# A change to a kernel

A Trainium2 kernel in raw Bass. Each change is traced through the code before it is run; then its result is given, and at the end why.

## The inputs

From the reference program:

~~~python
D_MODEL = 1024
BATCH = 1
SEQ = 2048
DEPTH = 1
D_LRU = D_MODEL // 2
D_CM = D_MODEL - D_LRU
D_MIX = D_LRU + D_CM
LRU_HEADS = 8
LRU_HEAD_DIM = D_LRU // LRU_HEADS
CM_GROUPS = 8
CONV_SHORT = 4
CONV_LONG = 31
LRU_C = 8.0
D_FF = ((8 * D_MODEL + 3 * 256 - 1) // (3 * 256)) * 256
D_IN = 2 * D_LRU + 2 * D_CM
EPS = 1e-6
kernel_name = "hymba_style_rglru_conformer_hybrid"
_drawn_inputs = setup_inputs
def setup_inputs(seed: int = 0) -> dict:
    key = jax.random.key(seed)
    ks = jax.random.split(key, 24)
    f32 = jnp.float32
    def nrm(k, shape, fan_in, scale=1.0):
        return jax.random.normal(k, shape, f32) * (scale * fan_in ** -0.5)
    def gain(k, shape):
        return 1.0 + 0.05 * jax.random.normal(k, shape, f32)
    def bias(k, shape):
        return 0.02 * jax.random.normal(k, shape, f32)
    u = jax.random.uniform(ks[9], (DEPTH, D_LRU), f32, 0.9, 0.999)
    a0 = u ** (1.0 / LRU_C)
    lru_lambda = jnp.log(a0) - jnp.log1p(-a0)
    return {
        "x": jax.random.normal(ks[0], (BATCH, SEQ, D_MODEL), f32),
        "norm_mix": gain(ks[1], (DEPTH, D_MODEL)),
        "w_in": nrm(ks[2], (DEPTH, D_MODEL, D_IN), D_MODEL),
        "conv4_w": nrm(ks[3], (DEPTH, CONV_SHORT, D_LRU), CONV_SHORT),
        "conv4_b": bias(ks[4], (DEPTH, D_LRU)),
        "gate_a_w": nrm(ks[5], (DEPTH, LRU_HEADS, LRU_HEAD_DIM, LRU_HEAD_DIM), LRU_HEAD_DIM),
        "gate_a_b": bias(ks[6], (DEPTH, D_LRU)),
        "gate_x_w": nrm(ks[7], (DEPTH, LRU_HEADS, LRU_HEAD_DIM, LRU_HEAD_DIM), LRU_HEAD_DIM),
        "gate_x_b": bias(ks[8], (DEPTH, D_LRU)),
        "lru_lambda": lru_lambda,
        "dw31_w": nrm(ks[10], (DEPTH, CONV_LONG, D_CM), CONV_LONG),
        "dw31_b": bias(ks[11], (DEPTH, D_CM)),
        "cm_ln_g": gain(ks[12], (DEPTH, D_CM)),
        "cm_ln_b": bias(ks[13], (DEPTH, D_CM)),
        "out_norm_lru": gain(ks[14], (DEPTH, D_LRU)),
        "out_norm_cm": gain(ks[15], (DEPTH, D_CM)),
        "w_out": nrm(ks[16], (DEPTH, D_MIX, D_MODEL), D_MIX, 0.5),
        "norm_ffn": gain(ks[17], (DEPTH, D_MODEL)),
        "w_gate": nrm(ks[18], (DEPTH, D_MODEL, D_FF), D_MODEL),
        "w_up": nrm(ks[19], (DEPTH, D_MODEL, D_FF), D_MODEL),
        "w_down": nrm(ks[20], (DEPTH, D_FF, D_MODEL), D_FF, 0.5),
        "norm_final": gain(ks[21], (D_MODEL,)),
    }
def setup_inputs(seed=0):
    import zlib
    import numpy as np
    out = dict(_drawn_inputs(seed))
    spreads = {}
    factors = {'gate_a_b': 8.0,
     'gate_x_b': 8.0,
     'dw31_b': 4.316,
     'cm_ln_g': 2.988,
     'cm_ln_b': 8.0,
     'out_norm_lru': 4.092,
     'out_norm_cm': 3.473,
     'norm_ffn': 3.088}
    for name, (base, spread) in spreads.items():
        noise = np.random.default_rng([zlib.crc32(name.encode()), seed]).standard_normal(out[name].shape)
        drawn = base * np.exp(spread * noise) if base else spread * noise
        out[name] = __import__('jax').numpy.asarray(drawn.astype(out[name].dtype))
    for name, factor in factors.items():
        out[name] = (out[name] * factor).astype(out[name].dtype)
    return out
~~~

## The kernel

This version passes the check below. Parts that the changes do not touch are left out, as marked.

~~~python
from contextlib import ExitStack
import concourse.bass as bass
from concourse import mybir
ALU = mybir.AluOpType
ACT = mybir.ActivationFunctionType
F32 = mybir.dt.float32
F32R = mybir.dt.float32r
BF16 = mybir.dt.bfloat16
P = 128
TILE = 512
KIB = 1024
EPS = 1e-6
LRU_C = 8.0
SCRATCH = 1024
def hybrid_block(nc, x, norm_mix, w_in, conv4_w, conv4_b, gate_a_w, gate_a_b, gate_x_w, gate_x_b,
                 lru_lambda, dw31_w, dw31_b, cm_ln_g, cm_ln_b, out_norm_lru, out_norm_cm,
                 w_out, norm_ffn, w_gate, w_up, w_down, norm_final, out):
    S, D = x.shape[1], x.shape[2]
    CH = conv4_b.shape[1]
    NJ = CH // P
    KD = D // P
    KH = KD // 2
    F = w_gate.shape[2]
    TAPS4, TAPS31 = conv4_w.shape[1], dw31_w.shape[1]
    HALF = 2 * TILE
    NH = S // HALF
    NS = HALF // TILE
    NT = S // P
    TPH = HALF // P
    UNITS = NH * NJ
    PPAIRS = 2 * UNITS
# ... lines 32 to 37 stand in the diff
    outr = out.rearrange("a (t p) d -> (a t) p d", p=P)
    w_in_r = w_in.rearrange("a (k p) n -> p (a k) n", p=P)
# ... lines 40 to 43 left out
    R_DW, R_DWB = 0, TAPS31
    R_C4 = R_DWB + 1
    R_C4B = R_C4 + TAPS4
    R_BA, R_BX, R_LAM, R_LNG, R_LNB, R_ONL, R_ONC = range(R_C4B + 1, R_C4B + 8)
# ... lines 48 to 54 stand in the diff
    with ExitStack() as ctx:
        base = (nc.sbuf_base + 63) // 64 * 64
        def at(name, shape, dt, offset):
            return nc.alloc_sbuf_tensor_at(name, shape, dt, offset=base + offset)
        def sem(name):
            return ctx.enter_context(nc.semaphore(name))
        h_hi = at("h_hi", [P, KD, HALF], F32R, 0)
        h_lo = at("h_lo", [P, KD, HALF], F32R, 32 * KIB)
        wo_hi = at("wo_hi", [P, KD, D], F32R, 0)
        wo_lo = at("wo_lo", [P, KD, D], F32R, 32 * KIB)
        a_lo = [at(f"a_lo{n}", [P, KH, TILE], F32R, (64 + 8 * n) * KIB) for n in range(7)]
        a_raw = [at(f"a_raw{n}", [P, KH, TILE], F32, (64 + 8 * n) * KIB) for n in range(7)]
# ... lines 67 to 77 left out
        quad = at("quad", [P, 4, TILE], F32, 136 * KIB)
# ... lines 79 to 86 left out
        x2 = [at(f"x2_{t}", [P, D], F32, o * KIB) for t, o in enumerate(x2_at)]
        gfin = at("gfin", [P, D], F32, 200 * KIB)
        junk2 = at("junk2", [P, D], BF16, 214 * KIB)
        w_hi = [at(f"w_hi{s}", [P, 2, KD, P], F32R, (64 + 16 * s) * KIB) for s in range(2)]
        w_lo = [at(f"w_lo{s}", [P, 2, KD, P], F32R, (72 + 16 * s) * KIB) for s in range(2)]
# ... lines 92 to 94 left out
        c_lo = at("c_lo", [P, HALF], F32R, 116 * KIB)
        prod = [at(f"prod{n}", [P, HALF], F32, o * KIB) for n, o in enumerate((180, 112))]
# ... lines 97 to 103 stand in the diff
        sg = at("sg", [P, HALF], F32, 156 * KIB)
        dst = [at(f"dst{s}", [P, HALF], F32, (160 + 4 * s) * KIB) for s in range(2)]
        y_raw = [at(f"y_raw{n}", [P, KD, P], F32, o * KIB) for n, o in enumerate((90, 112, 144, 148, 156, 160))]
        y_hi = [at(f"y_hi{n}", [P, KD, P], F32R, int(o * KIB)) for n, o in enumerate((104, 120, 152, 160, 188.125, 128))]
        y_lo = [at(f"y_lo{n}", [P, KD, P], F32R, o * KIB) for n, o in enumerate((96, 124, 156, 164, 180, 132))]
        xt = [at(f"xt{s}", [P, D], F32, o * KIB) for s, o in enumerate((168, 172, 176, 160, 164, 200, 208, 212))]
# ... lines 110 to 113 left out
        row = [at(f"row{n}", [P, D], F32, (168 + 4 * n) * KIB) for n in range(4)]
# ... lines 115 to 120 left out
        hn = [at(f"hn{s}", [P, D], F32, (208 + 4 * s) * KIB) for s in range(2)]
# ... lines 122 to 128 left out
        ident = small("ident", P)
# ... lines 130 to 155 left out
        SPP = len(CHUNKS)
# ... lines 157 to 175 left out
        ps = [ctx.enter_context(nc.psum_tensor(f"ps{b}", [P, TILE], F32)) for b in range(4)]
        acc = ctx.enter_context(nc.psum_tensor("acc", [P, HALF], F32))
        ps += [acc[:, 0:TILE], acc[:, TILE:HALF]]
        ps += [ctx.enter_context(nc.psum_tensor(f"ps{b}", [P, TILE], F32)) for b in (6, 7)]
        ps = [b[:, :] for b in ps]
# ... lines 181 to 200 left out
        s_wlo = sem("w_lo_ready")
# ... lines 202 to 231 left out
        s_nstd = sem("ln_std")
# ... lines 233 to 238 left out
        s_rsty = sem("rms_lru_read")
# ... lines 240 to 244 left out
        s_ylo = sem("y_lo_ready")
# ... lines 246 to 255 stand in the diff
        s_sum0 = sem("first_half_sums")
        s_ald = [sem(f"a_loaded{n}") for n in range(7)]
# ... lines 258 to 273 left out
        s_qld = sem("quad_loaded")
# ... lines 275 to 288 left out
        FIRST_APART = 1
# ... lines 290 to 301 left out
        DIRECT = (0, TPH // 2, TPH // 2 + 1)
        TURNED = {3: (0, 1), 4: (2, 3)}
# ... lines 304 to 324 left out
        def aux_x(g):
            return g if g < TPH else g + NS * (NJ - 1)
        def aux_g(u, st):
            return (TPH if u < NJ - 1 else NT) + NS * u + st
# ... lines 329 to 332 left out
        def yb(w):
            return 4 + w if w < 2 else (w + 1) % 2 if w < TPH else 2 + w % 2
        def from_sbuf(w):
# ... lines 336 to 341 stand in the diff
        def w_loaded(q):
            return s_w[q % 2], 32 * (q // 2 + 1) + (16 if q % 2 else -16)
        def turn_bank(g, b):
            return ps[6 + b] if g >= TPH or g % 2 == 0 else ps[2 + b] if g < TPH // 2 else ps[4 + b]
        def w_out_loaded(n):
            q = PPAIRS + n
# ... lines 348 to 353 left out
        def _(sp_):
# ... lines 355 to 357 left out
            def load_pair(q):
                u, which = divmod(q, 2)
                j = u % NJ
                if q >= 2:
                    sp_.wait_ge(s_wlo, FIRST_APART + q - 1)
# ... lines 363 to 383 left out
            sp_.dma_start(g_row[:, :], norm_mix.broadcast_to([P, D])).then_inc(s_gmix, 16)
            rows = [(dw31_w[0], R_DW, TAPS31), (dw31_b, R_DWB, 1), (conv4_w[0], R_C4, TAPS4), (conv4_b, R_C4B, 1),
# ... lines 386 to 410 left out
            def load_w_out(n):
                if n < 2:
                    sp_.wait_ge(s_wlo, FIRST_APART + PPAIRS + n - 1)
# ... lines 414 to 421 left out
            def load_y(w):
# ... lines 423 to 425 left out
                if w in DIRECT:
                    for half in (slice(0, NJ // 2), slice(NJ // 2, NJ)):
                        sp_.dma_start(y_raw[yb(w)][:, half], y_scr[half, :, cols].rearrange("j p s -> p j s")
# ... lines 429 to 431 left out
                sp_.dma_start(y_raw[yb(w)][:, NJ:KD], d_scr[:, :, cols].rearrange("j p s -> p j s")).then_inc(s_yl[w % 2], 16)
# ... lines 433 to 436 left out
            def store_x2(w):
                sp_.wait_ge(s_hn, w + 1)
# ... lines 439 to 449 stand in the diff
                lo, hi = (slice(0, KH), slice(KH, KD))
                if i is None:
# ... lines 452 to 454 left out
                for n, (k, c) in enumerate(((hi, 0), (lo, 0), (hi, 1), (lo, 1))):
                    sp_.dma_start(m_raw[b][:, n], source[:, k, cols[c]]).then_inc(s_mraw[b], 16)
            load_raw(2)
            load_raw(3)
            for u in range(UNITS):
# ... lines 460 to 467 left out
                elif u == UNITS - 1:
# ... lines 469 to 471 left out
                    sp_.wait_ge(s_pair[3], PPAIRS - 1)
# ... lines 473 to 495 left out
            sp_.wait_ge(s_wlo, FIRST_APART + PPAIRS + 3)
            sp_.dma_start(g_row[:, :], norm_ffn.broadcast_to([P, D])).then_inc(s_gmix, 16)
# ... lines 498 to 509 left out
            for w in range(NT):
# ... lines 511 to 522 left out
                if w == 4:
                    sp_.wait_ge(s_ylo, max(DIRECT) + 1)
# ... lines 525 to 529 left out
                for turned in TURNED.get(w, (w - 1,) if 5 <= w < NT - 1 else ()):
                    store_h2(turned)
                if 2 <= w < NT - 2:
# ... lines 533 to 543 stand in the diff
            load_matrix(1)
            for w in (NT - 2, NT - 1):
                sp_.wait_ge(s_outf[2], w + 1)
                sp_.wait_ge(s_outf[3], w + 1)
                sp_.dma_start(x2_scr[w], row[w % 4][:, :]).then_inc(s_x2st[w % 2], 16)
# ... lines 549 to 556 stand in the diff
                    sp_.dma_start(hs_scr[n, :, k], quad[:, source]).then_inc(s_qst, 16)
            def store_operand(m, h, i, at_step):
                step = FI * h + at_step
                source, done = {3: (gt[h][:, 0, 0:TILE], (s_fm, 3 * step + 1)), 4: (gt[h][:, 1, TILE:HALF], (s_fm, 3 * step + 3)),
# ... lines 561 to 563 left out
                sp_.wait_ge(*done)
                sp_.dma_start(f_scr[m, i, :, h].rearrange("a p s -> (a p) s") if not isinstance(i, int)
                              else f_scr[m, i, :, h], source).then_inc(s_fst[m - 1], 16)
# ... lines 567 to 574 left out
                    load_matrix(b, i + 1) if not isinstance(i, int) else load_matrix(2 * (i + 1) + b)
            for h in range(NH):
                for i in range(QUADS[-1] + 2 if h == 0 else 0):
# ... lines 578 to 584 stand in the diff
                        k = QUADS.index(i)
                        if k:
# ... lines 587 to 596 left out
                if h + 1 < NH:
                    next_matrices(h, FI - 1, FI - 1)
# ... lines 599 to 607 stand in the diff
            def load_step(j):
                p, k = STEPS[j]
                m, (c0, c1) = DOWN_ORDER[p], CHUNKS[k]
                if p == 0 or k == 0:
                    sp_.wait_ge(s_fst[m - 1], 16 * (NH * FI - (j < 3)))
                if j >= 2:
                    sp_.wait_ge(s_dlo, 2 * (j - 1))
                sp_.dma_start(f_raw[j % 2][:, 0:c1 - c0].rearrange("p c (h s) -> p c h s", h=NH),
                              f_scr[m, c0:c1].rearrange("c p h s -> p c h s")).then_inc(s_dld[j % 2], 16)
                for n, (r, dh) in enumerate(WD[m][:2]):
# ... lines 618 to 633 left out
            sp_.wait_ge(s_f21, NH * FI)
# ... lines 635 to 650 left out
            sp_.dma_start(outr[row_tile(NB - 1, 0)][:, TILE:D], last_row[:, TILE:D]).then_inc(s_ost, 16)
# ... lines 652 to 655 left out
        def _(pool):
            g = nc.gpsimd
            g.memset(ident[:, :], 0.0).then_inc(s_init, 1)
# ... lines 659 to 669 left out
            def split_lo(q):
                pool.wait_ge(s_whi, FIRST_APART + q + 1)
                g.tensor_tensor(w_lo[q % 2][:, :, :, :], w_raw[q % 2][:, :, :, :], f32(w_hi[q % 2][:, :, :, :]),
                                ALU.subtract).then_inc(s_wlo, 1)
# ... lines 674 to 676 left out
            for e in range(2):
# ... lines 678 to 680 left out
                g.tensor_tensor(w_lo[0][:, e], w_raw[0][:, e], f32(w_hi[0][:, e]), ALU.subtract).then_inc(s_wlo, 1)
# ... lines 682 to 722 left out
            def fold(m, what):
                into = ny[m] if what == "lru" else nsq[m]
                source = nd[m] if what == "mean" else into
                pool.wait_ge(*{"mean": (s_nld[m], 32), "lru": (s_sqy, m + 1), "var": (s_sq, m + 1),
                               "cm": (s_sq2, m + 1)}[what])
                g.tensor_tensor(into[:, 0:2], source[:, 0:2], source[:, 2:4], ALU.add).then_inc(s_fold, 1)
# ... lines 729 to 740 left out
            for u in range(UNITS):
# ... lines 742 to 754 left out
                if u == UNITS - 1:
                    pool.wait_ge(s_conv4, UNITS)
                    y_lo_part(0)
                    pool.wait_ge(s_wlo, FIRST_APART + PPAIRS + WOQ)
# ... lines 759 to 811 left out
            def hidden(m, i, n, h):
                c, st, source, what = ((0, 0, y2s, "11"), (1, 0, u2s, "12"), (1, 1, p5s, "22"))[n]
                tile = gt[h][:, c, st * TILE:(st + 1) * TILE]
                pool.wait_ge(s_c, summed_quarter(m, what))
# ... lines 816 to 822 stand in the diff
                        continue
                    if waits:
                        pool.wait_ge(s_qs, 4 * k + waits)
                    g.tensor_tensor(quad[:, into], quad[:, x1], quad[:, x2_], op).then_inc(s_qs, 1)
            def gate_block(m, i, first=False, k=None, behind=None):
                if behind is None:
# ... lines 829 to 832 left out
                if k is not None:
# ... lines 834 to 881 left out
            pool.wait_ge(s_fsd, 2 * NH * FI)
# ... lines 883 to 888 left out
        def _(act):
# ... lines 890 to 895 left out
            def split_hi(q):
# ... lines 897 to 899 left out
                a.copy(w_hi[q % 2][:, :, :, :], w_raw[q % 2][:, :, :, :]).then_inc(s_whi, 1)
            def x_std(g):
                act.wait_ge(*x_loaded(g))
                step(a.activation(junk[:, :], xt[xb(g)][:, :], ACT.Square, accum_out=ssq[:, g:g + 1]))
                a.activation(rstd[:, g:g + 1], ssq[:, g:g + 1], ACT.Sqrt, bias=eps[:, 0:1], scale=1.0 / D).then_inc(s_std, 1)
            def x_hi(g):
                i = g % TPH
                for b in range(2):
                    act.wait_ge(s_aux_done[b], aux_x(g) + 1)
                    if g == TPH and b == 0:
                        act.wait_ge(s_pair[1], PPAIRS // NH)
                    if g == TPH + TPH // 2 and b == 0:
                        act.wait_ge(s_pair[3], PPAIRS // NH)
# ... lines 913 to 920 left out
            def norm_std(m, bank):
                act.wait_ge(s_var, m + 1)
                a.activation(nrs[m][:, :], ps[bank], ACT.Sqrt, bias=eps[:, 0:1]).then_inc(s_nstd, 1)
            def norm_rms_lru(m, bank):
                act.wait_ge(s_rm2, m + 1)
                a.activation(rms[:, 8 * m:8 * m + 8:2], ps[bank][:, 0:4], ACT.Sqrt, bias=eps[:, 0:1]).then_inc(s_rsty, 1)
# ... lines 927 to 941 stand in the diff
                s = u % 2
                cols = slice(st * TILE, (st + 1) * TILE)
                done = 2 * u + (1 if first else 2)
                act.wait_ge(s_pair[2 * st], done)
                if first:
# ... lines 947 to 949 left out
                    a.copy(glu[s][:, PAD31 + st * TILE:PAD31 + (st + 1) * TILE], ps[2 * st]).then_inc(s_free[2 * st], 1)
                else:
                    if st == 0 and u >= 1:
                        act.wait_ge(s_prod, (TAPS4 - 1) * u)
                    a.copy(xl[:, PAD4 + st * TILE:PAD4 + (st + 1) * TILE], ps[2 * st]).then_inc(s_free[2 * st], 1)
# ... lines 955 to 967 left out
                act.wait_ge(s_pair[2 * st + 1], done)
                if first:
                    if u >= 1:
                        act.wait_ge(s_glu, (NS + 1) * (u - 1) + st + 1)
                    a.activation(sg[:, cols], ps[2 * st + 1], ACT.Sigmoid).then_inc(s_free[2 * st + 1], 1)
                else:
                    if st == 0 and u >= 2:
                        act.wait_ge(s_yst[s], 16 * (u // 2))
                    a.activation(gel[s][:, cols], ps[2 * st + 1], ACT.Gelu_apprx_tanh).then_inc(s_free[2 * st + 1], 1)
# ... lines 977 to 1001 left out
            def gates(u, tiles=range(NS)):
                j = u % NJ
                for st in tiles:
# ... lines 1005 to 1008 left out
                    a.activation(decay_of(u)[:, cols], ps[6], ACT.Sigmoid, bias=col(j, R_BA)).then_inc(s_rr, 1)
# ... lines 1010 to 1012 left out
                    a.activation(ib[:, cols], ps[7], ACT.Sigmoid, bias=col(j, R_BX)).then_inc(s_ir, 1)
# ... lines 1014 to 1031 left out
            def w_out_hi(n):
                act.wait_ge(*w_out_loaded(n))
                if n == 0:
                    act.wait_ge(s_pair[3], PPAIRS)
# ... lines 1036 to 1039 left out
            def c_split(u):
# ... lines 1041 to 1043 left out
                a.copy(c_hi[:, :], cv[u % 2][:, :]).then_inc(s_chi, 1)
            def y_split(w):
# ... lines 1046 to 1048 left out
                elif w == 1:
                    act.wait_ge(s_wlo, FIRST_APART + PPAIRS + 1)
# ... lines 1051 to 1054 left out
                if w in DIRECT:
# ... lines 1056 to 1058 left out
                    a.copy(y_hi[yb(w)][:, NJ:KD], late).then_inc(s_yhi, 1)
                else:
                    a.copy(y_hi[yb(w)][:, :, :], y_raw[yb(w)][:, :, :]).then_inc(s_yhi, 1)
# ... lines 1062 to 1080 left out
            a.copy(gw_hi[:, :, :, :], gw_raw[:, :, :, :]).then_inc(s_gws, 1)
# ... lines 1082 to 1131 left out
            y_split(2)
            gate_functions(UNITS - 1)
# ... lines 1134 to 1148 stand in the diff
                a.activation(rstd[:, w:w + 1], ssq[:, w:w + 1], ACT.Sqrt, bias=eps[:, 0:1], scale=1.0 / D
                             ).then_inc(s_std2, 1)
            def a_high(n):
                a.copy(a_hi[n][:, :, :], a_raw[n][:, :, :]).then_inc(s_ahi, 1)
            def raw_hi(m, b, count):
                act.wait_ge(s_mraw[b], 64 * count)
                a.copy(b_hi[b][:, :, :, :], m_raw[b][:, 0:3]).then_inc(s_mhi, 1)
            def sums_hi(m, b):
                act.wait_ge(s_t, 4 * m + 4)
                a.copy(t_hi[b][:, :, :, :], t_sum[b][:, :, :, :]).then_inc(s_mhi, 1)
            row_std(0)
            root(UNITS - 1)
            norm_rms_lru(1, 7)
            norm_std(1, 6)
# ... lines 1163 to 1170 stand in the diff
                    norm_rms_cm(1, 5)
# ... lines 1172 to 1180 stand in the diff
                        if m == 2:
                            norm_rms_lru(m, 4)
                    if w - first == 3:
                        norm_swish(m)
                    if w - first == 4:
                        norm_rms_cm(m, 5)
                if w == NT - 1:
                    act.wait_ge(s_sum0, 4)
                    act.wait_ge(s_out[1], NT)
                    a_high(2)
# ... lines 1191 to 1204 stand in the diff
            act.wait_ge(s_out[3], NT)
            BANK_Y, BANK_Z, BANK_X = ps[4], ps[0], (ps[5], ps[1])
# ... lines 1207 to 1216 left out
            def copy_y(m, i, b, first=False):
# ... lines 1218 to 1222 left out
                a.copy(y2s[:, :], BANK_Y).then_inc(s_copy, 1)
            def copy_p5(m, i, b, first=False):
# ... lines 1225 to 1227 left out
                elif not first:
                    act.wait_ge(s_fm, 3 * i)
                a.copy(p5s[:, :], BANK_Z).then_inc(s_copy, 1)
            def copy_u2(m, i, b, first=False):
# ... lines 1232 to 1234 left out
                elif not first:
# ... lines 1236 to 1242 stand in the diff
                    act.wait_ge(s_pr[6], m)
# ... lines 1244 to 1249 left out
                if starts is None:
# ... lines 1251 to 1265 stand in the diff
            def up_block(m, i, h, first=False, ends=None):
# ... lines 1267 to 1286 left out
            def chunks_hi(j, f_free=None, wd_free=None):
# ... lines 1288 to 1291 left out
                a.copy(f_hi[j % 3][:, 0:n], f_raw[j % 2][:, 0:n]).then_inc(s_dhi, 1)
# ... lines 1293 to 1296 left out
                a.copy(wd_hi[j % 3][:, 0:n], wd_raw[j % 2][:, 0, 0:n]).then_inc(s_dhi, 1)
# ... lines 1298 to 1325 left out
            a.activation(rms[:, 0:1], ssq[:, 0:1], ACT.Identity, bias=eps[:, 0:1], scale=1.0 / D).then_inc(s_std2, 1)
# ... lines 1327 to 1333 left out
            a.activation(last_row[:, TILE:D], last_row[:, TILE:D], ACT.Copy, scale=rstd[:, NT - 1:NT]).then_inc(s_std2, 1)
        @block.vector
        def _(dve):
# ... lines 1337 to 1359 left out
            def parameters():
                dve.wait_ge(s_part, 2)
                v.tensor_copy(par[:, :], ps[3][:, 0:NJ * NR]).then_inc(s_parc, 1)
# ... lines 1363 to 1416 left out
            def norm_inverse(m):
                dve.wait_ge(s_nstd, m + 1)
# ... lines 1419 to 1442 left out
            def w_out_lo(n):
                dve.wait_ge(s_whi, FIRST_APART + PPAIRS + n + 1)
# ... lines 1445 to 1449 left out
                ins.then_inc(s_wlo, 1)
# ... lines 1451 to 1516 left out
            def conv31(u):
# ... lines 1518 to 1521 left out
                done = {}
# ... lines 1523 to 1529 left out
                for n in range(EVENS):
# ... lines 1531 to 1539 left out
                    dve.wait_ge(s_dve, done["even"])
                    counted("even", v.scalar_tensor_tensor(out=even, in0=t[:, k:k + HALF:2], scalar=col(j, R_DW + k),
                                                           in1=even, op0=ALU.mult, op1=ALU.add))
                    if k + 1 < TAPS31:
                        dve.wait_ge(s_dve, done["odd"])
# ... lines 1545 to 1551 left out
                dve.wait_ge(s_dve, done["even"])
                v.scalar_tensor_tensor(out=d[:, 2:HALF:2], in0=even[:, 1:TILE], scalar=bias, in1=d[:, 1:HALF - 1:2],
                                       op0=ALU.add, op1=ALU.add)
                counted("first", v.scalar_tensor_tensor(out=d[:, 0:1], in0=even[:, 0:1], scalar=bias,
                                                        in1=odd_halo[:, j:j + 1], op0=ALU.add, op1=ALU.add))
                dve.wait_ge(s_dve, done["first"])
# ... lines 1558 to 1562 left out
                for n in range(EVENS // 2):
                    beside(u, EVENS + 1 + n)
                    k = 2 * n
                    dve.wait_ge(s_dve, done["even" if n else "both"])
# ... lines 1567 to 1570 left out
                    else:
                        dve.wait_ge(s_dve, done["odd"])
# ... lines 1573 to 1576 left out
                dve.wait_ge(s_dve, done["odd"])
# ... lines 1578 to 1583 left out
            def a_low(h, n):
                dve.wait_ge(s_ahi, 7 * h + n + 1)
                v.tensor_tensor(a_lo[n][:, :, :], a_raw[n][:, :, :], f32(a_hi[n][:, :, :]), ALU.subtract
                                ).then_inc(s_alo_dve, 1)
            def first_half_sum(n):
# ... lines 1589 to 1595 stand in the diff
                                ).then_inc(s_sum0, 1)
            def weight_sum(m, b, n, loaded=None):
# ... lines 1598 to 1610 left out
            def row_scaled(w):
                dve.wait_ge(s_std2, w + 1)
                step(v.reciprocal(rstd[:, w:w + 1], rstd[:, w:w + 1]))
                if w == 0:
                    dve.wait_ge(s_gmix, 48)
# ... lines 1616 to 1624 stand in the diff
                        norm_centre(m, 4)
                    if w - first == 2:
                        norm_scale(m)
            for w in range(NT):
# ... lines 1629 to 1631 left out
                elif w > 2:
                    add_row(w, first_weight_sums if w == NT - 1 else lambda: norm_between(w))
# ... lines 1634 to 1642 stand in the diff
                if w in SUM_AT:
                    for n in range(2):
                        first_half_sum(2 * SUM_AT.index(w) + n)
            BANK_X = (ps[5], ps[1])
# ... lines 1647 to 1656 left out
            def sum12(m, i, b, h, first=False):
# ... lines 1658 to 1661 left out
                v.tensor_tensor(u2s[:, :] if b else gt[h][:, 1, 0:TILE], u2s[:, :], ps[0], ALU.add).then_inc(s_c, 1)
# ... lines 1663 to 1694 left out
            def matrix_block(m, i, b, h, first=False, count=None, last=False, early=(), late=(), second=False):
                if first and not b:
# ... lines 1697 to 1701 left out
                    dve.wait_ge(s_hn, NT)
# ... lines 1703 to 1706 left out
                else:
# ... lines 1708 to 1719 left out
                    if not b:
                        f_sum(2, i - 1, h, second)
# ... lines 1722 to 1727 stand in the diff
                    f_sum(0, i, h, first and h == 0)
# ... lines 1729 to 1802 left out
            v.tensor_tensor(last_row[:, TILE:D], last_row[:, TILE:D], gfin[:, TILE:D], ALU.mult).then_inc(s_fsq, 1)
# ... lines 1804 to 1813 left out
        def _(pe):
            def product(bank, lhs, rhs, chunks, start=True, stop=True, before=None, more=False):
                for n, c in enumerate(chunks):
# ... lines 1817 to 1821 left out
                    mm = pe.matmul(bank, lhs[1](c), rhs[0](c), start=False, stop=last, skip_group_check=more)
                return mm
            def pair(whi, wlo, hhi, hlo, used, tile_ready=None, turn=None):
                for st in range(NS):
# ... lines 1826 to 1828 left out
                    for e in range(2):
                        if used is not None:
                            pe.wait_ge(s_free[2 * st + e], used)
                        product(ps[2 * st + e],
                                (lambda k: whi[:, e, k], lambda k: wlo[:, e, k]),
                                (lambda k: hhi[:, k, cols], lambda k: hlo[:, k, cols]),
                                range(KD), before=turn and (lambda k: turn(st, e, k))).then_inc(s_pair[2 * st + e], 1)
            def turn_x(g):
                pe.wait_ge(s_xn, g + 1)
                for b in range(2):
# ... lines 1839 to 1842 left out
                    for k in range(4):
                        c = (4 * b + k) * P
                        mm = pe.transpose(turn_bank(g, b)[:, k * P:(k + 1) * P], xt[xb(g)][:, c:c + P], ident[:, :])
                    mm.then_inc(s_aux_done[b], 1)
            def free_aux(b, use):
                turned = sum(aux_x(g) < use for g in range(NT))
                gates = sum(aux_g(u, st) < use for u in range(UNITS) for st in range(NS))
                if turned:
                    pe.wait_ge(s_hlo, 2 * (turned - 1) + b + 1)
# ... lines 1852 to 1861 left out
            def norm_rows(m, what, bank, done):
                tile, chunks = summed(m, what)
                for j in range(chunks):
                    mm = pe.matmul(ps[bank], mean_w[:, :], tile[:, j], start=j == 0, stop=j == chunks - 1)
                mm.then_inc(done, 1)
            def norm_columns(m, what, bank, done):
                tile, chunks = summed(m, what)
                for t in range(TILE // P):
                    for j in range(chunks):
                        mm = pe.matmul(ps[bank][:, t:t + 1], tile[:, j, t * P:(t + 1) * P], mean_w[:, 0:1],
                                       start=j == 0, stop=j == chunks - 1)
                mm.then_inc(done, 1)
# ... lines 1874 to 1886 left out
            for b in range(2):
                mm = pe.matmul(ps[4 + b], ones[0:1, :], g_line[:, b * TILE:(b + 1) * TILE], start=True, stop=True)
            mm.then_inc(s_part, 1)
# ... lines 1890 to 1893 left out
            def turn_parameters():
                pe.wait_ge(s_par, 16 * 11)
                for j in range(NJ):
                    mm = pe.transpose(ps[3][:, j * NR:(j + 1) * NR], par_rows[0:NR, j * P:(j + 1) * P], ident[0:NR, 0:NR])
                mm.then_inc(s_part, 1)
            def project(q):
                h, r = divmod(q, 2 * NJ)
                pe.wait_ge(s_wlo, q + 1 if q == 0 else FIRST_APART + q + 1)
                def tiles(st):
                    pe.wait_ge(s_hlo, 2 * (h * TPH + (st + 1) * TILE // P) - (q == st == 0))
                    if q == 0 and st == 1:
                        pe.wait_ge(s_parc, 1)
                def turn(st, e, k):
# ... lines 1907 to 1916 left out
                    if q == 0 and (st, e, k) == (0, 0, KH):
                        pe.wait_ge(s_hlo, TPH)
                    if q == 0 and (st, e, k) == (0, 1, 0):
                        pe.wait_ge(s_wlo, FIRST_APART + 1)
# ... lines 1921 to 1928 left out
            def gates_ready(u):
# ... lines 1930 to 1934 left out
                if u == N0 + 1:
                    pe.wait_ge(s_rsty, 1)
                    pe.wait_ge(s_nstd, 1)
# ... lines 1938 to 1955 left out
            pe.wait_ge(s_free[3], PPAIRS)
# ... lines 1957 to 1973 stand in the diff
                if w == 4:
                    pe.wait_ge(s_conv31, UNITS)
                    norm_sums_cm(1, 5)
                for m, first in NORM_STEP.items():
                    if w - first == 4:
                        pe.wait_ge(s_nstd, m + 1)
                        norm_sums_cm(m, 5)
            def norm_steps(w):
                for m, first in NORM_STEP.items():
                    if w - first == 1:
                        pe.wait_ge(*((s_conv31, UNITS) if m == 2 else (s_rsty, m)))
# ... lines 1985 to 1994 left out
            for w in range(NT):
                b = yb(w)
                pe.wait_ge(s_ylo, w + 1)
                for group in range(2):
                    if group:
                        norm_sums(w)
                    if w == 0:
                        pe.wait_ge(s_wlo, FIRST_APART + PPAIRS + WOQ // 2 * (group + 1))
                    for dh in range(2):
# ... lines 2004 to 2009 left out
                        elif e == 3:
                            gates_tile(UNITS - 1, 1)
                            pe.wait_ge(s_dc, 2)
                        product(ps[e],
# ... lines 2014 to 2016 left out
                if w == 1:
                    free_aux(1, AUX_USES)
# ... lines 2019 to 2026 stand in the diff
                    if (new_half, n) in A_LO_POOL:
# ... lines 2028 to 2034 left out
                elif n == 1:
# ... lines 2036 to 2047 left out
                product(BANKS[b][n], (lambda k: whi[b][:, c, k], lambda k: wlo[b][:, c, k]),
                        (lambda k: a_hi[n][:, k], lambda k: a_lo[n][:, k]), range(KH), start=n < 3, more=n >= 3
                        ).then_inc(s_pr[n], 1)
            def two_matrices(m, i, new_half=None, first=False, last=False, next_half=None, between=None):
                for b in range(2):
                    for n in range(1, 6):
                        if between and not b:
                            between(n)
                        matrix_product(n, m + b, i, b, None if b else new_half, first)
                    if b == 0:
                        matrix_product(0, m + 1, i, 1, None, first)
                    elif not last:
# ... lines 2060 to 2067 stand in the diff
            pe.wait_ge(s_rsty, 4)
            pe.wait_ge(s_rsts, 4)
            matrix_product(0, 0, 0, 0, 0, first=True)
            two_matrices(0, 0, new_half=0, first=True, between=last_rows)
            for h in range(NH):
# ... lines 2073 to 2076 left out
                two_matrices(MH * (h + 1) - 2, FI * (h + 1) - 1, last=h + 1 == NH, next_half=None if h else 1)
            DOWN = (2, 3, 6, 7, 4, 5, 0, 1)
            def down_product(j, e, first, last):
                c0, c1 = step_chunks(j)
                s, rows = j % 3, slice(e * P, (e + 1) * P)
# ... lines 2082 to 2084 left out
            def down_step(j):
                p, k = STEPS[j]
                pe.wait_ge(s_dlo, 2 * j + 2)
                for e in range(NB):
                    if j == 0 and e == 4:
                        pe.wait_ge(s_f21, NH * FI)
                    if p and k == 0:
                        pe.wait_ge(s_downf, NB * (p - 1) + e + 1)
                    mm = down_product(j, e, k == 0, k == SPP - 1)
                    if k == SPP - 1:
                        mm.then_inc(s_down, 1)
                if k < SPP - 1:
                    mm.then_inc(s_down, 1)
# ... lines 2098 to 2102 left out
            for e in range(NB):
                mm = down_product(last - 1, e, False, False)
                if e == 0:
                    mm.then_inc(s_down, 1)
# ... lines 2107 to 2125 left out
~~~

## The check

Each version is built for the chip and then run in the instruction-level simulator with its race detector on. The run must end, and the outputs must be finite and agree with the reference within bounds. A version can fail by a data race, a semaphore race, a deadlock, NaN or inf, wrong values, a read of memory that it has not written, or a refusal by the build. The simulator fills memory that was never written with NaN and refuses most reads of bytes that still belong to an earlier tile.

## Change 1, to the kernel above

~~~diff
--- before.py
+++ after.py
@@ -32,6 +32,8 @@
     FI = F // P // 2
     WOQ = KD // 2
     HD = gate_a_w.shape[2]
+    SQ = 32
+    SQS = P // SQ
     PAD4, PAD31 = TAPS4 - 1, TAPS31 - 1
     assert D == 2 * CH == 1024 and F % (2 * P) == 0 and S == NH * HALF and NH == 2
     xr = x.rearrange("a (t p) d -> (a t) p d", p=P)
@@ -48,7 +50,7 @@
     NR = R_ONC + 1
     d_scr = nc.dram_tensor("d_scr", [NJ, P, S], F32).ap()
     y_scr = nc.dram_tensor("y_scr", [NJ, P, S], F32).ap()
-    h2_scr = nc.dram_tensor("h2_scr", [NH, P, KD, HALF], F32).ap()
+    h2_scr = nc.dram_tensor("h2_scr", [NH, SQ, KD, SQS, HALF], F32).ap()
     hs_scr = nc.dram_tensor("hs_scr", [4, P, KD // 2, TILE], F32).ap()
     f_scr = nc.dram_tensor("f_scr", [8, FI, P, NH, TILE], F32).ap()
     x2_scr = nc.dram_tensor("x2_scr", [NT, P, D], F32).ap()
@@ -97,7 +99,7 @@
         gw_hi = at("gw_hi", [P, NJ, 2, P], F32R, 120 * KIB)
         gw_lo = at("gw_lo", [P, NJ, 2, P], F32R, 124 * KIB)
         w_raw = [at(f"w_raw{s}", [P, 2, KD, P], F32, o * KIB) for s, o in enumerate((128, 136, 200, 208))]
-        h2t = [at(f"h2t{s}", [P, KD, P], F32, (136 + 4 * s) * KIB) for s in range(2)]
+        h2t = [at(f"h2t{s}", [P, D // SQ, SQ], F32, o * KIB) for s, o in enumerate((136, 140, 184, 188))]
         uw = [at(f"uw{n}", [P, HALF], F32, o * KIB) for n, o in enumerate((144, 184))]
         su = at("su", [P, HALF], F32, 148 * KIB)
         ib = at("ib", [P, HALF], F32, 152 * KIB)
@@ -246,10 +248,9 @@
         s_out = [sem(f"out_bank_done{b}") for b in range(4)]
         s_outf = [sem(f"out_bank_read{b}") for b in range(4)]
         s_xr = [sem(f"residual_loaded{n}") for n in range(4)]
-        s_tr = [sem(f"turned{b}") for b in range(2)]
         s_std2 = sem("std2_ready")
         s_hn = sem("hn_ready")
-        s_h2c = sem("h2_copied")
+        s_turned = sem("hn_squares_turned")
         s_h2st = [sem(f"h2_stored{n}") for n in range(2)]
         s_x2st = [sem(f"x2_stored{n}") for n in range(2)]
         s_a0 = sem("first_half_loaded")
@@ -336,6 +337,8 @@
             m = w // (TILE // P)
             first = w % (TILE // P)
             return m, nd[m][:, :, first * P:(first + 1) * P]
+        def hb(w):
+            return w % 4 if w < TPH else w % 2
         def decay_of(u):
             return uw[u // (UNITS - 1)]
         AUX_USES = NT + NS * UNITS
@@ -439,11 +442,15 @@
                 sp_.dma_start(x2_scr[w], row[w % 4][:, :]).then_inc(s_x2st[w % 2], 16)
             def store_h2(w):
                 h, i = divmod(w, TPH)
-                sp_.wait_ge(s_h2c, 2 * (w + 1))
-                sp_.dma_start(h2_scr[h, :, :, i * P:(i + 1) * P], h2t[w % 2][:, :, :]).then_inc(s_h2st[w % 2], 16)
-            def quarter(h, a):
+                sp_.wait_ge(s_turned, w + 1)
+                for t in range(SQS):
+                    sp_.dma_start(h2_scr[h, :, :, :, i * P + t * SQ:i * P + (t + 1) * SQ].rearrange("j k q s -> j (k q) s"),
+                                  h2t[hb(w)][t * SQ:(t + 1) * SQ]).then_inc(s_h2st[w % 2], 16)
+            def load_quarter(n, h, a, done):
                 half, st = {"A11": (0, 0), "A12": (1, 0), "A21": (0, 1), "A22": (1, 1)}[a]
-                return h2_scr[h, :, half * KH:(half + 1) * KH, st * TILE:(st + 1) * TILE]
+                for q in range(SQS):
+                    sp_.dma_start(a_raw[n][q * SQ:(q + 1) * SQ],
+                                  h2_scr[h, :, half * KH:(half + 1) * KH, q, st * TILE:(st + 1) * TILE]).then_inc(done, 16)
             def load_matrix(m, i=None):
                 b = m % 2
                 source = (w_gate_r, w_up_r)[b]
@@ -533,11 +540,11 @@
                     load_residual(w + 2)
                 if w == LOAD_AT:
                     for n in range(2):
-                        sp_.wait_ge(s_h2st[n], 16 * TPH // 2)
+                        sp_.wait_ge(s_h2st[n], 16 * SQS * TPH // 2)
                     sp_.wait_ge(s_out[3], TPH)
                 if LOAD_AT <= w < LOAD_AT + 2:
                     for n, a in (((6, "A22"), (5, "A21")), ((1, "A11"), (0, "A12")))[w - LOAD_AT]:
-                        sp_.dma_start(a_raw[n][:, :, :], quarter(0, a)).then_inc(s_a0, 16)
+                        load_quarter(n, 0, a, s_a0)
                 if w == LOAD_AT + 2:
                     load_matrix(0)
             sp_.wait_ge(s_out[3], NT)
@@ -549,8 +556,11 @@
             for w in (NT - 2, NT - 1):
                 store_h2(w)
             def load_quad(k):
-                for n, a in enumerate(("A11", "A12", "A21", "A22")):
-                    sp_.dma_start(quad[:, n], quarter(1, a)[:, k]).then_inc(s_qld, 16)
+                for n, (half, st) in enumerate(((0, 0), (1, 0), (0, 1), (1, 1))):
+                    for q in range(SQS):
+                        sp_.dma_start(quad[q * SQ:(q + 1) * SQ, n],
+                                      h2_scr[1, :, half * KH + k, q, st * TILE:(st + 1) * TILE]
+                                      ).then_inc(s_qld, 16)
             def store_quad(k):
                 sp_.wait_ge(s_qs, 4 * (k + 1))
                 for n, source in enumerate((3, 0, 1, 2)):
@@ -578,7 +588,7 @@
                     next_matrices(h, i, i)
                     if i == QUADS[0]:
                         for n in range(2):
-                            sp_.wait_ge(s_h2st[n], 16 * NT // 2)
+                            sp_.wait_ge(s_h2st[n], 16 * SQS * NT // 2)
                     if i - 1 in QUADS:
                         store_quad(QUADS.index(i - 1))
                     if i in QUADS:
@@ -599,9 +609,11 @@
                     sp_.wait_ge(s_qst, 64 * len(QUADS))
                     for n in range(7):
                         sp_.wait_ge(s_pr[n], MH)
-                        source = {0: quarter(1, "A12"), 1: quarter(1, "A11"), 6: quarter(1, "A22")}.get(n)
-                        sp_.dma_start(a_raw[n][:, :, :], hs_scr[n - 2] if source is None else source
-                                      ).then_inc(s_ald[n], 16)
+                        source = {0: "A12", 1: "A11", 6: "A22"}.get(n)
+                        if source is None:
+                            sp_.dma_start(a_raw[n][:, :, :], hs_scr[n - 2]).then_inc(s_ald[n], 16)
+                        else:
+                            load_quarter(n, 1, source, s_ald[n])
                         if n == 4:
                             store_operand(3, h, FI - 1, FI - 1)
                     store_f(h, FI - 1, FI - 1, (4,))
@@ -816,7 +828,7 @@
                 pool.wait_ge(s_silu, 4 * i + n + 1)
                 g.tensor_tensor(tile, tile, source[:, :], ALU.mult).then_inc(s_fm, 1)
             def quad_sums(k, part):
-                pool.wait_ge(s_qld, 64 * (k + 1))
+                pool.wait_ge(s_qld, 64 * SQS * (k + 1))
                 for n, (into, x1, op, x2_, waits) in enumerate(((3, 2, ALU.add, 3, 0), (2, 0, ALU.subtract, 2, 1),
                                                                 (0, 3, ALU.subtract, 0, 2), (1, 1, ALU.subtract, 0, 3))):
                     if n // 2 != part:
@@ -927,15 +939,13 @@
             def norm_rms_cm(m, bank):
                 act.wait_ge(s_rm1, m + 1)
                 a.activation(rms[:, 8 * m + 1:8 * m + 8:2], ps[bank][:, 0:4], ACT.Sqrt, bias=eps[:, 0:1]).then_inc(s_rsts, 1)
-            def norm_swish(m, between=None, turned=None):
+            def norm_swish(m, between=None):
                 act.wait_ge(s_dn, m + 1)
                 for j in range(NJ):
                     a.activation(nd[m][:, j], nd[m][:, j], ACT.Silu, scale=col(j, R_LNG), bias=col(j, R_LNB)
                                  ).then_inc(s_ysw, 1)
                 if between is not None:
                     y_split(between)
-                if turned is not None:
-                    h2_copy(turned)
                 act.wait_ge(s_ysw, NJ * (m + 1))
                 a.activation(nsq[m][:, :, :], nd[m][:, :, :], ACT.Square).then_inc(s_sq2, 1)
             def evacuate(u, st, first, between=()):
@@ -1134,15 +1144,6 @@
             squares_cm(1)
             two_minus(UNITS - 1)
             y_split(3)
-            def h2_copy(w):
-                if w == 0:
-                    act.wait_ge(s_wlo, FIRST_APART + PPAIRS + WOQ)
-                elif w >= 2:
-                    act.wait_ge(s_h2st[w % 2], 16 * (w // 2))
-                for b in range(2):
-                    act.wait_ge(s_tr[b], w + 1)
-                    a.copy(h2t[w % 2][:, 4 * b:4 * b + 4], ps[6 + b].rearrange("p (k s) -> p k s", k=4)
-                           ).then_inc(s_h2c, 1)
             def row_std(w):
                 act.wait_ge(s_outf[3], w + 1)
                 step(a.activation(junk[:, :], row[w % 4][:, :], ACT.Square, accum_out=ssq[:, w:w + 1]))
@@ -1163,8 +1164,7 @@
             for w in range(NT):
                 if w == 1:
                     row_std(1)
-                    norm_swish(1, between=DIRECT[1], turned=0)
-                    h2_copy(1)
+                    norm_swish(1, between=DIRECT[1])
                 if 4 <= w < NT - 1:
                     y_split(w + 1)
                 if w == 4:
@@ -1172,9 +1172,6 @@
                 for m, first in NORM_STEP.items():
                     if w - first == 1:
                         squares_lru(m)
-                        if w == 4:
-                            h2_copy(2)
-                            h2_copy(3)
                         squares_cm(m)
                     if w - first == 2:
                         norm_std(m, 5)
@@ -1191,14 +1188,12 @@
                     sums_hi(0, 0)
                     a_high(3)
                     row_std(w)
-                if 5 <= w < NT - 1:
-                    h2_copy(w - 1)
                 if 1 < w < NT - 1:
                     row_std(w)
                 if w - NORM_STEP[3] == 3:
                     norm_rms_lru(3, 4)
                 if w == LOAD_AT + 3:
-                    act.wait_ge(s_a0, 64)
+                    act.wait_ge(s_a0, 64 * SQS)
                     a_high(0)
                     a_high(1)
                     raw_hi(0, 0, 1)
@@ -1236,7 +1231,7 @@
                     act.wait_ge(s_fm, 3 * i - 1)
                 a.copy(u2s[:, :], BANK_X[b]).then_inc(s_copy, 1)
             def second_a_high(n):
-                act.wait_ge(s_ald[n], 16)
+                act.wait_ge(s_ald[n], 16 * (SQS if n in (0, 1, 6) else 1))
                 a_high(n)
             def gate_block(m, i, h, first=False, starts=None):
                 if not first:
@@ -1251,15 +1246,12 @@
                     raw_hi(m + 1, 1, i + 1)
                 copy_p5(m, i, 0, first)
                 if starts == 0:
-                    h2_copy(NT - 2)
                     a_high(6)
                 silu(i, 0, h)
                 copy_u2(m, i, 0, first)
                 if starts == 1:
                     second_a_high(6)
                 sums_hi(m + 1, 1)
-                if starts == 0:
-                    h2_copy(NT - 1)
                 silu(i, 1, h)
                 silu(i, 2, h)
                 copy_y(m + 1, i, 1)
@@ -1589,7 +1581,7 @@
                 into, x1, op, x2_ = ((2, 5, ALU.add, 6), (5, 1, ALU.subtract, 5), (3, 2, ALU.subtract, 1),
                                      (4, 0, ALU.subtract, 3))[n]
                 if n == 0:
-                    dve.wait_ge(s_a0, 64)
+                    dve.wait_ge(s_a0, 64 * SQS)
                 else:
                     dve.wait_ge(s_sum0, n)
                 v.tensor_tensor(a_raw[into][:, :, :], a_raw[x1][:, :, :], a_raw[x2_][:, :, :], op
@@ -1616,9 +1608,15 @@
                     dve.wait_ge(s_rm1, 1)
                     dve.wait_ge(s_wlo, FIRST_APART + PPAIRS + WOQ)
                 if w >= 2:
-                    dve.wait_ge(s_tr[1], w - 1)
+                    dve.wait_ge(s_turned, w - 1)
                 v.scalar_tensor_tensor(out=hn[w % 2][:, :], in0=row[w % 4][:, :], scalar=rstd[:, w:w + 1],
                                        in1=g_row[:, :], op0=ALU.mult, op1=ALU.mult).then_inc(s_hn, 1)
+            def row_turned(w):
+                dve.wait_ge(s_hn, w + 1)
+                before = [o for o in range(w) if hb(o) == hb(w)]
+                if before:
+                    dve.wait_ge(s_h2st[w % 2], 16 * SQS * (before[-1] // 2 + 1))
+                v.transpose(h2t[hb(w)].rearrange("p b i -> p (b i)"), hn[w % 2][:, :]).then_inc(s_turned, 1)
             def norm_between(w):
                 for m, first in NORM_STEP.items():
                     if w - first == 1:
@@ -1634,9 +1632,15 @@
                 if w == NT - 1:
                     a_low(0, 3)
                 if w == 3:
+                    row_turned(0)
+                    row_turned(1)
                     row_scaled(2)
                 if w == 1 or 3 <= w < NT - 2:
                     row_scaled(w)
+                if w == 3:
+                    row_turned(2)
+                if 3 <= w < NT - 2:
+                    row_turned(w)
                 for m, first in NORM_STEP.items():
                     if w - first == 4:
                         norm_rms(m)
@@ -1722,6 +1726,9 @@
                         f_sum2(i - 1, h, second)
                 sum12(m, i, b, h, first)
                 sum22(m, i, b, h, first)
+                if first and not b:
+                    row_turned(NT - 2)
+                    row_turned(NT - 1)
                 for n in late:
                     a_low(1, n)
                 if b and not late:
@@ -1957,17 +1964,6 @@
             norm_mean(1, 3)
             gates_ready(UNITS - 1)
             gates_tile(UNITS - 1, 0)
-            def turn_h2(w):
-                pe.wait_ge(s_hn, w + 1)
-                for b in range(2):
-                    if w:
-                        pe.wait_ge(s_h2c, 2 * (w - 1) + b + 1)
-                    else:
-                        pe.wait_ge(s_nstd if b == 0 else s_rsty, 2)
-                    for k in range(4):
-                        c = (4 * b + k) * P
-                        mm = pe.transpose(ps[6 + b][:, k * P:(k + 1) * P], hn[w % 2][:, c:c + P], ident[:, :])
-                    mm.then_inc(s_tr[b], 1)
             for b in range(4):
                 pe.wait_ge(s_free[b], PPAIRS)
             def norm_sums(w):
@@ -2019,8 +2015,6 @@
                     norm_sums_lru(1, 7)
                     free_aux(0, AUX_USES)
                     norm_var(1, 6)
-                for turned in TURNED.get(w, (w - 1,) if 5 <= w < NT - 1 else ()):
-                    turn_h2(turned)
             BANKS = [[ps[4], ps[5], ps[0], ps[5], ps[0], ps[5], ps[5]], [ps[4], ps[1], ps[0], ps[1], ps[0], ps[1], ps[1]]]
             def matrix_product(n, m, i, b, new_half=None, first=False):
                 if new_half is not None:
@@ -2060,8 +2054,6 @@
                         matrix_product(0, m + 2, i + 1, 0, next_half)
                     matrix_product(6, m + b, i, b, None if b else new_half, first)
             def last_rows(n):
-                if n in (4, 5):
-                    turn_h2(NT - 6 + n)
                 if n == 2:
                     for e in range(2):
                         pe.wait_ge(s_outf[e], NT)
~~~

### Trace

1. Hunks in order.
 - SQ=32, SQS=4 appear; `h2_scr` becomes [NH, 32, KD, 4, HALF].
 - `h2t` grows from two 4 KiB slots (136, 140) to four (136, 140, 184, 188).
 - `s_tr` and `s_h2c` go; `s_turned` comes. `hb(w)` gives the slot: w % 4 below 8, then w % 2.
 - `store_h2` becomes four DMAs on `s_h2st[w % 2]`; `load_quarter` becomes four DMAs per quarter.
 - The `LOAD_AT` and quad loads and the second-half loads from `h2_scr`, with their counts, are scaled by SQS.
 - ScalarE loses `h2_copy`; its `s_a0` and `s_ald` waits are scaled.
 - VectorE: `row_scaled` waits on `s_turned`; `row_turned` is new and is called at w = 3 onward and in the first `matrix_block`.
 - TensorE loses `turn_h2` on banks 6 and 7.

2. Is the new layout right? VectorE transposes 32×32 blocks only, as the Trainium skill's VectorE page states, so `h2t[32t+j, b, i]` holds token 32t+i, channel 32b+j. With b = 4k+q, channel is 128k+32q+j. The store maps `j (k q) s` from rows t*32, with shape [32, 32, 32] on both sides. The load puts `h2_scr[h, :, k, q, s]` at partitions 32q+j, which is channel 32q+j of chunk k. This agrees with the old [P, KD, s] form. `load_quad` uses half*KH+k with the same q rule: [32, 512] on both sides. Values are right.

3. Do the scaled counts agree? `s_a0`: two quarters at `LOAD_AT` and two after it, four DMAs each, 16·16 = 256 = 64·SQS. `s_qld`: 16 DMAs per k, 256 each. `s_ald[0,1,6]`: 64; the others 16, as `second_a_high` states. `s_h2st[n]` at `QUADS[0]`: 8 rows × 4 × 16 = 512 = 16·4·8. All close.

4. Is `hn` protected? At w = 3 VectorE runs turned(0), turned(1), scaled(2), scaled(3), turned(2), turned(3). `row_scaled(3)` waits `s_turned` ≥ 2, already there. Each transpose waits `s_hn` ≥ w+1, which orders its read behind the producing write on the same engine. Closed by `dve.wait_ge(s_hn, w + 1)`.

5. Are the new slots free? h2t[3] at 188..192 overlaps y_hi[4] (188.125), used for w = 0 through `yb(0)` = 4. `row_turned(3)` follows scaled(3), which waits `s_std2` ≥ 4, hence `row_std(3)`, hence `s_outf[3]` ≥ 4, hence bank 3 of a later row than TensorE's row 0. That closes. h2t[2] at 184 overlaps uw[1], the decay of unit 7; the lines of its last reader are left out, so nothing is rested on it. For h2t[0] and [1], the former ScalarE wait on `s_wlo` for WOQ stands in the `row_scaled` lines shown.

6. Do removed TensorE and ScalarE blocks leave a dangling wait? `s_tr` and `s_h2c` have no reader among the printed lines after the change. `turn_h2(0)` carried the waits `s_nstd` and `s_rsty` ≥ 2 for banks 6 and 7; later `pe.wait_ge(s_rsty, 4)` and `pe.wait_ge(s_nstd, m + 1)` in `norm_sums` come before the down phase, so bank reuse is covered.

7. Can it deadlock? SP stores 0 and 1 at its w = 3 (`TURNED`), 2 and 3 at w = 4, then w−1 from w = 5. `row_turned(4)` at VectorE's w = 4 needs store 0, whose own wait is `s_turned` ≥ 1, behind SP's earlier waits. Rows 14 and 15 are turned in the first `matrix_block` after `sum12` and `sum22`; SP has issued `load_matrix(1)` before it waits for them. No cycle is seen.

8. Is `h2t` reuse guarded? `row_turned` waits `s_h2st[w % 2]` ≥ `16 * SQS * (before[-1] // 2 + 1)`. By hand:
 - w = 0..3: no predecessor, no wait.
 - w = 4: slot 0, predecessor 0, wait `s_h2st[0]` ≥ 64.
 - w = 5: slot 1, predecessor 1, wait `s_h2st[1]` ≥ 64.
 - w = 6: slot 2, predecessor 2, wait ≥ 128.
 - w = 8: slot 0, predecessor 4, wait ≥ 192.
 - w = 10: slot 0, predecessor 8, wait ≥ 320.
 - w = 14: slot 0, predecessor 12, wait ≥ 448.

9. Which increments can meet 64 at w = 4? Stores 0 and 2 both post to `s_h2st[0]`, 64 each. Store 2 waits only `s_turned` ≥ 3, and `row_turned(2)` has an empty `before`, so nothing makes store 0 finish before store 2 is issued. SP's printed waits between them (`s_ylo` at w == 4) do not concern `s_h2st`. VectorE turns row 2 at its w = 3 and reaches `row_turned(4)` one trip later, and that wait holds back neither turned(2) nor store 2.

 So eight DMAs, 128 in all, may be in flight towards one semaphore while the wait asks for 64. The Trainium skill's DMA page says two DMAs in flight on one semaphore can fill an earlier count, and that completion is not FIFO per issuing engine. For example 48 from store 0 and 16 from store 2 satisfy it, and the transpose then writes h2t[0] while store 0 still reads part of it.

10. Was this so before? The old `h2_copy(w)` waited `16 * (w // 2)`, every earlier store of that parity: for w = 2 it needed store 0 complete before row 2 could be copied and stored. One store per semaphore was in flight. Four slots on two semaphores broke that. The wait is also below what may be posted at w = 5 (stores 1 and 3), w = 6 (128 wanted, stores 0, 2 and 4 may post 192), w = 7, 8 and 9 (192 of 256). From w = 10 the target equals all increments issued by then, so the tail is exact: 320 of 320, 448 of 448.

11. Does another printed line order store 0 before turned(4)? `s_h2st` is otherwise waited only at `LOAD_AT` and `QUADS[0]`, both on SP. At `LOAD_AT` the first-half loads read rows 0 to 7, so the store of row 7 must already be issued, which is later than w = 4. `row_scaled(4)` waits `s_turned` and `s_std2`, neither tied to a store. Nothing closes it.

12. Weighing. Layout, counts, `hn` reuse and cycles hold; the left-out reader of uw[1] stays open. The first fault met is the wait at `row_turned(4)`, value 64 on `s_h2st[0]`, which increments of two unordered stores can meet. A detector would be expected to name it at the semaphore; the overwrite of h2t[0] is its data side and ranks next. A pass would need completions of one queue to be taken as ordered, which the skill denies. The forecast is a semaphore race.

Verdict before the run: it fails with a semaphore race (chance of passing: 21 in 100).

### Result

The version failed with a semaphore race.

~~~text
SemaphoreRace: DVE (I-4935) waits for semaphore $198 h2_stored0 >= 64, which can be met by SP (I-424) (incremented it to 16), SP (I-425) (incremented it to 32), SP (I-426) (incremented it to 48), SP (I-427) (incremented it to 64) and also by SP (I-447) (incremented it to 80), SP (I-448) (incremented it to 96), SP (I-449) (incremented it to 112), SP (I-450) (incremented it to 128): on hardware the wait may pass after either.
~~~

## Trying a fix

Steps 8 and 9 found it: h2_stored0 >= 64 is DVE's wait in row_turned(4); I-424 to I-427 are store 0, I-447 to I-450 store 2. A repair needs one semaphore per h2t slot; both SP waits must count likewise.

~~~diff
--- before.py
+++ after.py
@@ -252,5 +252,5 @@
         s_hn = sem("hn_ready")
         s_turned = sem("hn_squares_turned")
-        s_h2st = [sem(f"h2_stored{n}") for n in range(2)]
+        s_h2st = [sem(f"h2_stored{n}") for n in range(4)]
         s_x2st = [sem(f"x2_stored{n}") for n in range(2)]
         s_a0 = sem("first_half_loaded")
@@ -446,5 +446,5 @@
                 for t in range(SQS):
                     sp_.dma_start(h2_scr[h, :, :, :, i * P + t * SQ:i * P + (t + 1) * SQ].rearrange("j k q s -> j (k q) s"),
-                                  h2t[hb(w)][t * SQ:(t + 1) * SQ]).then_inc(s_h2st[w % 2], 16)
+                                  h2t[hb(w)][t * SQ:(t + 1) * SQ]).then_inc(s_h2st[hb(w)], 16)
             def load_quarter(n, h, a, done):
                 half, st = {"A11": (0, 0), "A12": (1, 0), "A21": (0, 1), "A22": (1, 1)}[a]
@@ -540,6 +540,6 @@
                     load_residual(w + 2)
                 if w == LOAD_AT:
-                    for n in range(2):
-                        sp_.wait_ge(s_h2st[n], 16 * SQS * TPH // 2)
+                    for n in range(4):
+                        sp_.wait_ge(s_h2st[n], 16 * SQS * TPH // 4)
                     sp_.wait_ge(s_out[3], TPH)
                 if LOAD_AT <= w < LOAD_AT + 2:
@@ -588,6 +588,6 @@
                     next_matrices(h, i, i)
                     if i == QUADS[0]:
-                        for n in range(2):
-                            sp_.wait_ge(s_h2st[n], 16 * SQS * NT // 2)
+                        for n in range(4):
+                            sp_.wait_ge(s_h2st[n], 16 * SQS * sum(hb(o) == n for o in range(NT)))
                     if i - 1 in QUADS:
                         store_quad(QUADS.index(i - 1))
@@ -1616,5 +1616,5 @@
                 before = [o for o in range(w) if hb(o) == hb(w)]
                 if before:
-                    dve.wait_ge(s_h2st[w % 2], 16 * SQS * (before[-1] // 2 + 1))
+                    dve.wait_ge(s_h2st[hb(w)], 16 * SQS * len(before))
                 v.transpose(h2t[hb(w)].rearrange("p b i -> p (b i)"), hn[w % 2][:, :]).then_inc(s_turned, 1)
             def norm_between(w):
~~~

Each slot's next store follows, through s_turned, the row_turned that waited for all its earlier stores, so no later increment can fill the count. Slots 0 and 1 reach 384, slots 2 and 3 reach 128; at LOAD_AT each needs 128. Two semaphores are added, where s_tr and s_h2c had freed three and s_turned took one. The main risk is a hidden overlap at 184 or 188 KiB, such as the left-out last reader of uw[1]. Chance of passing: 82 in 100.

The patched version passed the check.

The pass confirms that no increment now meets the wait early, and that the new totals end the run. The patch cures the fault, and it was not run on a chip. The try says that a repair needs one semaphore per slot, but that is one repair and not the only one: with the two semaphores kept, a wait for `16 * SQS * (w // 2)` would ask for every earlier store of the parity and would also close this race (not run, and whether such a version ends is not shown). It gives up no part of the change and adds no order between slots. The counts at `LOAD_AT` and `QUADS[0]` follow from the new posting and were not tested alone. In the patched version no further place shows the slip. The left-out reader of uw[1] stays unseen, though the run met no race there.

## Why change 1 failed

A wait for at least a count may be met by an increment that can fill the count in place of one it counted and that is ordered neither after the wait nor after the increments that it counted. This is the check's rule, and it fits the chip, where DMA completion is not FIFO per issuing engine. Before the change `16 * (w // 2)` asked for every earlier store of that parity. A chip could be harmed: the transpose may overwrite a slot that is still being read (not run).

The trace in hindsight. The forecast was right, for the right cause. Steps 8 and 9 decided it. Recounted, the waits in step 8 hold, as do the loads in step 3 (256 for `s_a0`, 512 at `QUADS[0]`).

Step 10 is false in "w = 7, 8 and 9 (192 of 256)": at w = 7 the wait is 128, of 192 that stores 1, 3 and 5 can post. 192 of 256 holds for 8 and 9.

Step 5 left the last reader of uw[1] open on left-out lines. The patched version keeps the slot at 184, and its pass in the simulator met no race there. The data overwrite ranked second goes with the same wait; the patched version does not have it.

To carry over. When a buffer gains slots, recount its completion semaphores: if two slots' DMAs post to one, a wait for the older store's count can be met by the newer one, unless the newer store's increments are ordered after that wait or after the increments that it counts, or the wait asks for everything issued.
